# Memory-attention prologue reordered to start with the value projection, and GQA/neighbourhood PV steps merged over pairs of units

A Trainium2 kernel in Tile, reviewed for correctness before it was run.

## The reference

~~~python
import math
import jax, jax.numpy as jnp
from jax import lax
import numpy as np
D_MODEL = 1024
BATCH = 1
SEQ = 512
DEPTH = 1
GRID_W = 64
HEAD_DIM = 64
NA_HEADS = 8
NA_KH_MAX = 8
NA_KW = 16
NA_QBLK = 16
NA_BAND = 2 * NA_KW
NA_W = NA_HEADS * HEAD_DIM
GQA_HEADS = 8
GQA_KV_HEADS = 2
GQA_QBLK = 128
ROPE_THETA = 10000.0
GQA_Q_W = GQA_HEADS * HEAD_DIM
GQA_KV_W = GQA_KV_HEADS * HEAD_DIM
MEM_TOKENS = 256
MEM_HEADS = 4
MEM_HEAD_DIM = 128
MEM_W = MEM_HEADS * MEM_HEAD_DIM
N_BRANCH = 3
BRANCH_WIDTH = 512
GATE_W = N_BRANCH * D_MODEL
IN_W = 3 * NA_W + GQA_Q_W + 2 * GQA_KV_W + MEM_W + GATE_W
N_EXPERTS = 16
EC_CAPACITY_FACTOR = 2
D_FF_EXPERT = 1024
LN_EPS = 1e-5
RMS_EPS = 1e-6
DN_ALPHA = (2 * DEPTH) ** 0.25
DN_BETA = (8 * DEPTH) ** -0.25
NEG_INF = -1e30
kernel_name = "hybrid_natten_gqa_mem_ec_moe_deepnorm"
def _split_points():
    sizes = (NA_W, NA_W, NA_W, GQA_Q_W, GQA_KV_W, GQA_KV_W, MEM_W)
    return tuple(int(v) for v in np.cumsum(sizes))
def layer_norm(x, g, b):
    xf = x.astype(jnp.float32)
    mu = jnp.mean(xf, axis=-1, keepdims=True)
    var = jnp.mean(jnp.square(xf - mu), axis=-1, keepdims=True)
    return ((xf - mu) * lax.rsqrt(var + LN_EPS) * g.astype(jnp.float32) + b.astype(jnp.float32)).astype(x.dtype)
def rms_norm(x, g):
    xf = x.astype(jnp.float32)
    ms = jnp.mean(jnp.square(xf), axis=-1, keepdims=True)
    return (xf * lax.rsqrt(ms + RMS_EPS) * g.astype(jnp.float32)).astype(x.dtype)
def axial_rope_tables(seq_len):
    t = jnp.arange(seq_len)
    row = (t // GRID_W).astype(jnp.float32)
    col = (t % GRID_W).astype(jnp.float32)
    half = HEAD_DIM // 2
    inv = ROPE_THETA ** (-jnp.arange(0, half, 2, dtype=jnp.float32) / half)
    ang = jnp.concatenate([row[:, None] * inv, col[:, None] * inv], axis=-1)
    return jnp.cos(ang), jnp.sin(ang)
def apply_rope(x, cos, sin):
    xf = x.astype(jnp.float32)
    x1, x2 = xf[..., 0::2], xf[..., 1::2]
    c, s = cos[None, :, None, :], sin[None, :, None, :]
    out = jnp.stack([x1 * c - x2 * s, x1 * s + x2 * c], axis=-1).reshape(x.shape)
    return out.astype(x.dtype)
def neighbourhood_attention(q, k, v, rpb):
    S, H, dh = q.shape
    rows = S // GRID_W
    kh = min(NA_KH_MAX, rows)
    ncb = GRID_W // NA_QBLK
    qg = q.reshape(rows, ncb, NA_QBLK, H, dh)
    kg = k.reshape(rows, GRID_W, H, dh)
    vg = v.reshape(rows, GRID_W, H, dh)
    r = jnp.arange(rows)
    row_start = jnp.clip(r - kh // 2, 0, rows - kh)
    key_rows = row_start[:, None] + jnp.arange(kh)
    cb = jnp.arange(ncb)
    band_start = jnp.clip(cb * NA_QBLK - NA_KW // 2, 0, GRID_W - NA_BAND)
    key_cols = band_start[:, None] + jnp.arange(NA_BAND)
    ri = key_rows[:, None, :, None]
    ci = key_cols[None, :, None, :]
    k_blk = kg[ri, ci]
    v_blk = vg[ri, ci]
    qcol = cb[:, None] * NA_QBLK + jnp.arange(NA_QBLK)
    col_start = jnp.clip(qcol - NA_KW // 2, 0, GRID_W - NA_KW)
    kc = key_cols[:, None, :]
    in_win = (kc >= col_start[:, :, None]) & (kc < col_start[:, :, None] + NA_KW)
    dr = key_rows - r[:, None]
    dc = jnp.clip(kc - qcol[:, :, None] + NA_KW - 1, 0, 2 * NA_KW - 2)
    bias = rpb[:, (dr + NA_KH_MAX - 1)[:, None, None, :, None], dc[None, :, :, None, :]]
    scores = jnp.einsum('rcqhd,rckwhd->hrcqkw', qg, k_blk,
                        preferred_element_type=jnp.float32) * (1.0 / math.sqrt(dh))
    scores = jnp.where(in_win[None, None, :, :, None, :], scores + bias.astype(jnp.float32), NEG_INF)
    p = jax.nn.softmax(scores, axis=(-2, -1))
    out = jnp.einsum('hrcqkw,rckwhd->rcqhd', p.astype(v.dtype), v_blk)
    return out.reshape(S, H * dh)
def gqa_attention(q, k, v, q_gain, k_gain, cos, sin):
    q = apply_rope(rms_norm(q, q_gain), cos, sin)
    k = apply_rope(rms_norm(k, k_gain), cos, sin)
    B, S, Hq, dh = q.shape
    hkv = k.shape[2]
    grp = Hq // hkv
    nblk = S // GQA_QBLK
    qb = q.reshape(B, nblk, GQA_QBLK, hkv, grp, dh).transpose(1, 0, 3, 4, 2, 5)
    scale = 1.0 / math.sqrt(dh)
    def block(qi):
        s = jnp.einsum('bkgqd,bskd->bkgqs', qi, k, preferred_element_type=jnp.float32) * scale
        p = jax.nn.softmax(s, axis=-1)
        return jnp.einsum('bkgqs,bskd->bqkgd', p.astype(v.dtype), v)
    out = lax.map(block, qb)
    return out.transpose(1, 0, 2, 3, 4, 5).reshape(B, S, Hq * dh)
def memory_attention(q, mk, mv):
    B, S, H, dm = q.shape
    s = jnp.einsum('bshd,bmhd->bhsm', q, mk, preferred_element_type=jnp.float32) * (1.0 / math.sqrt(dm))
    p = jax.nn.softmax(s, axis=-1)
    return jnp.einsum('bhsm,bmhd->bshd', p.astype(mv.dtype), mv).reshape(B, S, H * dm)
def expert_choice_ffn(x, w_router, w_gate_up, w_down):
    B, T, D = x.shape
    cap = EC_CAPACITY_FACTOR * T // N_EXPERTS
    logits = jnp.einsum('btd,de->bte', x, w_router, preferred_element_type=jnp.float32)
    aff = jax.nn.softmax(logits, axis=-1)
    gate, idx = lax.top_k(jnp.swapaxes(aff, 1, 2), cap)
    bidx = jnp.arange(B)[:, None, None]
    xs = x[bidx, idx]
    h = jnp.einsum('becd,edf->becf', xs, w_gate_up)
    hg, hu = jnp.split(h, 2, axis=-1)
    ye = jnp.einsum('becf,efd->becd', jax.nn.silu(hg) * hu, w_down)
    ye = ye * gate[..., None].astype(ye.dtype)
    return jnp.zeros_like(x).at[bidx, idx].add(ye)
def setup_inputs(seed: int = 0) -> dict:
    key = jax.random.key(seed)
    ks = jax.random.split(key, 20)
    def nrm(k, shape, scale):
        return jax.random.normal(k, shape, jnp.float32) * scale
    return {
        "x": nrm(ks[0], (BATCH, SEQ, D_MODEL), 1.0),
        "mem": nrm(ks[1], (BATCH, MEM_TOKENS, D_MODEL), 1.0),
        "w_in": nrm(ks[2], (DEPTH, D_MODEL, IN_W), D_MODEL ** -0.5),
        "b_gate": nrm(ks[3], (DEPTH, GATE_W), 0.1),
        "na_rpb": nrm(ks[4], (DEPTH, NA_HEADS, 2 * NA_KH_MAX - 1, 2 * NA_KW - 1), 0.05),
        "gqa_q_gain": 1.0 + nrm(ks[5], (DEPTH, HEAD_DIM), 0.1),
        "gqa_k_gain": 1.0 + nrm(ks[6], (DEPTH, HEAD_DIM), 0.1),
        "w_mem_kv": nrm(ks[7], (DEPTH, D_MODEL, 2 * MEM_W), D_MODEL ** -0.5),
        "w_branch": nrm(ks[8], (DEPTH, N_BRANCH, BRANCH_WIDTH, D_MODEL), BRANCH_WIDTH ** -0.5),
        "w_out": nrm(ks[9], (DEPTH, D_MODEL, D_MODEL), D_MODEL ** -0.5 * DN_BETA),
        "ln1_g": 1.0 + nrm(ks[10], (DEPTH, D_MODEL), 0.1),
        "ln1_b": nrm(ks[11], (DEPTH, D_MODEL), 0.02),
        "w_router": nrm(ks[12], (DEPTH, D_MODEL, N_EXPERTS), D_MODEL ** -0.5),
        "w_gate_up": nrm(ks[13], (DEPTH, N_EXPERTS, D_MODEL, 2 * D_FF_EXPERT), D_MODEL ** -0.5),
        "w_down": nrm(ks[14], (DEPTH, N_EXPERTS, D_FF_EXPERT, D_MODEL), D_FF_EXPERT ** -0.5 * DN_BETA),
        "ln2_g": 1.0 + nrm(ks[15], (DEPTH, D_MODEL), 0.1),
        "ln2_b": nrm(ks[16], (DEPTH, D_MODEL), 0.02),
    }
def reference(x, mem, w_in, b_gate, na_rpb, gqa_q_gain, gqa_k_gain, w_mem_kv, w_branch, w_out,
              ln1_g, ln1_b, w_router, w_gate_up, w_down, ln2_g, ln2_b):
    B, S, D = x.shape
    M = mem.shape[1]
    cos, sin = axial_rope_tables(S)
    for l in range(DEPTH):
        z = jnp.einsum('bsd,df->bsf', x, w_in[l])
        q_na, k_na, v_na, q_g, k_g, v_g, q_m, gate_logits = jnp.split(z, _split_points(), axis=-1)
        rpb = na_rpb[l]
        y_na = lax.map(lambda qkv: neighbourhood_attention(qkv[0], qkv[1], qkv[2], rpb),
                       (q_na.reshape(B, S, NA_HEADS, HEAD_DIM),
                        k_na.reshape(B, S, NA_HEADS, HEAD_DIM),
                        v_na.reshape(B, S, NA_HEADS, HEAD_DIM)))
        y_gqa = gqa_attention(q_g.reshape(B, S, GQA_HEADS, HEAD_DIM),
                              k_g.reshape(B, S, GQA_KV_HEADS, HEAD_DIM),
                              v_g.reshape(B, S, GQA_KV_HEADS, HEAD_DIM),
                              gqa_q_gain[l], gqa_k_gain[l], cos, sin)
        mkv = jnp.einsum('bmd,df->bmf', mem, w_mem_kv[l])
        mk, mv = jnp.split(mkv, 2, axis=-1)
        y_mem = memory_attention(q_m.reshape(B, S, MEM_HEADS, MEM_HEAD_DIM),
                                 mk.reshape(B, M, MEM_HEADS, MEM_HEAD_DIM),
                                 mv.reshape(B, M, MEM_HEADS, MEM_HEAD_DIM))
        branches = jnp.stack([y_na, y_gqa, y_mem], axis=2)
        proj = jnp.einsum('bsgk,gkd->bsgd', branches, w_branch[l])
        gates = jax.nn.sigmoid(gate_logits + b_gate[l]).reshape(B, S, N_BRANCH, D)
        merged = jnp.sum(gates * proj, axis=2)
        mix = jnp.einsum('bsd,de->bse', merged, w_out[l])
        x = layer_norm(DN_ALPHA * x + mix, ln1_g[l], ln1_b[l])
        ffn = expert_choice_ffn(x, w_router[l], w_gate_up[l], w_down[l])
        x = layer_norm(DN_ALPHA * x + ffn, ln2_g[l], ln2_b[l])
    return x
_drawn_inputs = setup_inputs
def setup_inputs(seed=0):
    import zlib
    import numpy as np
    out = dict(_drawn_inputs(seed))
    spreads = {}
    factors = {'b_gate': 8.0,
     'na_rpb': 26.693,
     'gqa_q_gain': 8.0,
     'gqa_k_gain': 8.0,
     'ln1_b': 2.799,
     'ln2_b': 2.869}
    for name, (base, spread) in spreads.items():
        noise = np.random.default_rng([zlib.crc32(name.encode()), seed]).standard_normal(out[name].shape)
        drawn = base * np.exp(spread * noise) if base else spread * noise
        out[name] = __import__('jax').numpy.asarray(drawn.astype(out[name].dtype))
    for name, factor in factors.items():
        out[name] = (out[name] * factor).astype(out[name].dtype)
    return out
~~~

## The kernel before

This version passed the check below.

Parts that the change does not touch are left out, as marked.

~~~python
import math
from contextlib import ExitStack
import concourse.bass as bass
import concourse.tile as tile
from concourse import mybir
from concourse.masks import make_identity
from concourse._compat import with_exitstack
F32 = mybir.dt.float32
F32R = mybir.dt.float32r
F16 = mybir.dt.float16
I32 = mybir.dt.int32
AF = mybir.ActivationFunctionType
ALU = mybir.AluOpType
AX = mybir.AxisListType
PSUM = bass.MemoryType.PSUM
P = 128
D = 1024
S = 512
KD = 8
NT = 4
NEXP = 16
CAP = 64
DN_ALPHA = 2.0 ** 0.25
LN_EPS = 1e-5
RMS_EPS = 1e-6
NEG = -1e30
RSQRT_SEED = float(0x5F3759DF)
N_UNITS = 74
RING = (("Q2", 2), ("Q1", 2), ("Q5", 2), ("Q7", 2), ("Q4", 2), ("Q3", 2), ("Q6", 2), ("raw", 1), ("Q9", 2), ("VS", 1),
        ("G1", 2), ("M", 2))
ROUNDS = {"raw": 1, "G1": 2, "VS": 2}
N_SINGLE = 10
FULL = 36
X_SCALE = 1024.0
A_SCALE = 16384.0
# ... lines 36 to 62 left out
def layer_kernel(ctx: ExitStack, tc: tile.TileContext, xt, xn, first0, wu, bgate, rpb, gains, wrt,
# ... lines 64 to 69 left out
    cp = ctx.enter_context(tc.tile_pool(name="cp", bufs=1))
    rp = ctx.enter_context(tc.tile_pool(name="rp", bufs=1))
    sp = ctx.enter_context(tc.tile_pool(name="sp", bufs=4))
    ps = ctx.enter_context(tc.tile_pool(name="ps", bufs=1, space=PSUM))
    ctx.enter_context(tc.manual_schedule())
    def R(tag, shape, name, dt=F32, bufs=None):
        return rp.tile(shape, dt, name=name, tag=tag, bufs=bufs)
    PS_BUFS = {"mm": 3, "S": 2, "T": 2, "Y": 1}
    def PB(tag, name, shape=(P, 512)):
        return ps.tile(list(shape), F32, name=name, tag=tag, bufs=PS_BUFS[tag])
    def small(shape, name, dt=F32, bufs=2):
        return sp.tile(shape, dt, name=name, tag=name, bufs=bufs)
    def hi_lo(hi, lo, src, ref=None):
        nc.scalar.copy(hi, src)
        hi = hi if ref is None else ref
        nc.vector.tensor_tensor(lo, src, hi.bitcast(F32), op=ALU.subtract)
    def rsqrt(y, v, hv, a):
        nc.vector.tensor_scalar(y.bitcast(I32), v.bitcast(I32), -0.5, RSQRT_SEED, op0=ALU.mult, op1=ALU.add)
# ... lines 88 to 92 left out
    def rsqrt_col(var, scale):
# ... lines 94 to 100 left out
        return y
    twins = {}
    att = []
    def twin(tag):
        if tag not in twins:
            if tag == "raw":
                t = R("raw", [P, 2, 1024], "raw_twin")
            else:
                if not att:
                    att.append(R("Q7", [P, 4, 1024], "att_twin"))
                t = att[0][:, 0:2] if tag == "P" else att[0][:, 2:4]
            twins[tag] = [t, 0]
        t = twins[tag]
        t[1] += 1
        return t[0][:, (t[1] - 1) % 2]
    los = R("Q9", [P, 4, 1024], "los", F32R)
    NV = 30
    wide_v = []
    def home(i):
        if NV + 2 <= i < NV + 4:
            if not wide_v:
                wide_v.append(R("Q3", [P, 4, 1024], "whl_v", F32R))
            j = 2 * (i - NV - 2)
            return wide_v[0][:, j], wide_v[0][:, j + 1]
        i = (i - 2 * (i >= NV + 4) - NV) % 3
        return los[:, 3] if i == 2 else R("hi", [P, 1024], f"whi{i}", F32R, bufs=2), los[:, i]
    class Stream:
        AHEAD_DMA = 2
        def __init__(self):
            self.nd = 0
            self.ns = 0
            self.used = 0
            self.raw = {}
            self.hl = {}
        def _dma(self):
            i = self.nd
            if 2 <= i < 10:
                if i in (2, 6):
                    self.wide = R("Q4" if i == 2 else "Q5", [P, 4, 1024], f"raw{i}")
                t = self.wide[:, (i - 2) % 4]
            else:
                t = twin("raw")
            nc.sync.dma_start(t, wu[i])
            self.raw[i] = t
            self.nd += 1
            for f in after.pop(i, ()):
                f()
        def _split(self):
            i = self.ns
            if i >= self.nd:
                self._dma()
            raw = self.raw.pop(i)
            if i == N_UNITS - 1:
                both = R("VS", [P, 2, 1024], "wlast", F32R)
                hi, lo = both[:, 0], both[:, 1]
            else:
                hi, lo = home(i)
            hi_lo(hi, lo, raw)
            self.hl[i] = (hi, lo)
            self.ns += 1
        def prefetch(self, n=2):
            while self.ns < min(N_UNITS, self.used + n):
                self._split()
            while self.nd < min(N_UNITS, self.ns + self.AHEAD_DMA):
                self._dma()
        def take(self, n=1):
            while self.ns < self.used + n:
                self._split()
            r = [self.hl.pop(self.used + j) for j in range(n)]
            self.used += n
            return r
    after = {}
    ws = Stream()
    fr = R("Q2", [P, 4, 768], "first")
    fh = R("M", [P, 4, 768], "firsth", F32R)
    fl = R("Q6", [P, 4, 768], "firstl", F32R)
    def first_part(t, k, o, n):
        return t[:, k // 2, o + (k % 2) * n:o + (k % 2) * n + n]
    class Mem:
        def __init__(self, t):
            self.t = t
        def __getitem__(self, ix):
            r = first_part(self.t, ix[1], 0, 256)
            return r[:, ix[2]] if len(ix) > 2 else r
    memh, meml = Mem(fh), Mem(fl)
    xh = R("G0", [P, KD, S], "xh", F32R)
    xl = R("G1", [P, KD, S], "xl", F32R)
    xr = R("Q1", [P, KD, S], "xr")
    def load_x(c):
        nc.sync.dma_start(xr[:, 2 * c:2 * c + 2], xt[:, 2 * c:2 * c + 2])
    for i in range(4):
        nc.sync.dma_start(fr[:, i], first0[:, i])
    ws.nd = 1
    for _ in range(5):
        ws._dma()
    for c in range(4):
        load_x(c)
        ws._dma()
    for i in range(4):
        hi_lo(fh[:, i], fl[:, i], fr[:, i])
    ws.hl[0] = None
    ws.ns = 1
    def split_x(c):
        hi_lo(xh[:, 2 * c:2 * c + 2], xl[:, 2 * c:2 * c + 2], xr[:, 2 * c:2 * c + 2])
    ident = cp.tile([P, P], F32, name="ident")
    make_identity(nc, ident)
    warm = PB("Y", "warm")
    for _ in range(9):
        nc.tensor.matmul(warm[:, :P], ident, ident, start=True, stop=True)
    consts = R("oh", [P, 504], "consts")
    csn_t = consts[:, :256].rearrange("p (m a i) -> p m a i", m=NT, a=2)
    nc.sync.dma_start(csn_t, csn)
    gain_t = consts[:, 256:384].rearrange("p (a d) -> p a d", a=2)
    nc.sync.dma_start(gain_t, bass.AP(tensor=gains.tensor, offset=gains.offset, ap=[[0, P], [64, 2], [1, 64]]))
    nc.gpsimd.tensor_scalar(gain_t[:, 0], gain_t[:, 0], 0.125, None, op0=ALU.mult)
    mask_t = consts[:, 384:480].rearrange("p (a d) -> p a d", a=3)
    nc.sync.dma_start(mask_t, nmask)
    bg_t = consts[:, 480:504]
    nc.sync.dma_start(bg_t, bgate)
    nc.gpsimd.tensor_scalar(bg_t, bg_t, 0.5, None, op0=ALU.mult)
    iota_t = cp.tile([P, CAP], F32, name="iota_t")
    nc.sync.dma_start(iota_t, iota)
    wr_t = cp.tile([P, KD, NEXP], F32, name="wr_t")
    nc.sync.dma_start(wr_t, wrt)
    lnT = cp.tile([P, 5, KD], F32, name="lnT")
    nc.sync.dma_start(lnT[:, :2], lnt)
    gb_s, gb_c, gb_t = (cp.tile([15, n], F32, name="gb_" + k)[:, :1] for k, n in (("s", 1), ("c", 1), ("t", 33)))
    pairs = cp.tile([P, 2, 64], F32, name="pairs")
    gsel = cp.tile([15, 4], F32R, name="gsel")
    nc.vector.tensor_reduce(gb_s, ident[:15, 9:15], axis=AX.X, op=ALU.add)
    nc.vector.tensor_scalar(gb_c, gb_s, -2.0, 1.0, op0=ALU.mult, op1=ALU.add)
    for i, (a, b) in enumerate(((7, 13), (8, 14), (0, 9))):
        nc.vector.tensor_tensor(gsel[:, i:i + 1], ident[:15, a:a + 1], ident[:15, b:b + 1], op=ALU.add)
    nc.vector.tensor_tensor(gb_t, ident[:15, 3:4], ident[:15, 11:12], op=ALU.add)
    nc.vector.tensor_tensor(gsel[:, 2:3], gsel[:, 2:3].bitcast(F32), gb_t, op=ALU.add)
    nc.vector.tensor_tensor(gb_t, ident[:15, 1:2], ident[:15, 10:11], op=ALU.add)
    for i in (4, 12):
        nc.vector.tensor_tensor(gsel[:, 3:4] if i == 12 else gb_t, gb_t, ident[:15, i:i + 1], op=ALU.add)
    gT = cp.tile([P, KD], F32, name="gT")
    nc.gpsimd.tensor_scalar(gT, lnT[:, 0], 1.0 / X_SCALE, None, op0=ALU.mult)
    def t_piece(acc, whi, wlo, rh, rl, nk):
        for k in range(nk):
# ... lines 243 to 245 left out
            nc.tensor.matmul(acc, w_l, rh[:, k], start=False, stop=(k == nk - 1))
    def t_unit(acc, u, rh, rl, low_last=False):
        h = u[0].rearrange("p (k c) -> p k c", k=KD)
        lo = u[1].rearrange("p (k c) -> p k c", k=KD)
        if low_last:
            for k in range(KD):
                nc.tensor.matmul(acc, h[:, k], rh[:, k], start=(k == 0), stop=False)
                nc.tensor.matmul(acc, h[:, k], rl[:, k], start=False, stop=False)
            for k in range(KD):
                nc.tensor.matmul(acc, lo[:, k], rh[:, k], start=False, stop=(k == KD - 1))
            return
        t_piece(acc, lambda k: h[:, k], lambda k: lo[:, k], rh, rl, KD)
    def n_chunk(acc, us, ah, al, m, hooks={}):
        c = slice(m * P, (m + 1) * P)
        for k in range(KD):
            hooks.get(k, lambda: None)()
            h = us[k // 4][0].rearrange("p (k c) -> p k c", k=4)[:, k % 4]
            lo = us[k // 4][1].rearrange("p (k c) -> p k c", k=4)[:, k % 4]
            nc.tensor.matmul(acc, ah[:, k, c], h, start=(k == 0), stop=False)
            nc.tensor.matmul(acc, ah[:, k, c], lo, start=False, stop=False)
            nc.tensor.matmul(acc, al[:, k, c], h, start=False, stop=(k == KD - 1))
    def wide_part(acc, u, kp, ah, al, m):
        c = slice(m * P, (m + 1) * P)
        h, lo = (x.rearrange("p (k c) -> p k c", k=2) for x in u)
        for k in range(2):
            kk = 2 * kp + k
            nc.tensor.matmul(acc, ah[:, kk, c], h[:, k], start=(kk == 0), stop=False)
            nc.tensor.matmul(acc, ah[:, kk, c], lo[:, k], start=False, stop=False)
            nc.tensor.matmul(acc, al[:, kk, c], h[:, k], start=False, stop=(kk == KD - 1))
    def spin(n):
        for _ in range(n):
            nc.tensor.matmul(warm[:, :P], ident, ident, start=True, stop=True)
    def first_unit(acc):
        for i in range(4):
            ks = (2 * i, 2 * i + 1)
            spin(1)
            for k in ks:
                nc.tensor.matmul(acc, first_part(fh, k, 512, P), memh[:, k], start=(k == 0), stop=False)
            spin(2)
            for k in ks:
                nc.tensor.matmul(acc, first_part(fh, k, 512, P), meml[:, k], start=False, stop=False)
                nc.tensor.matmul(acc, first_part(fl, k, 512, P), memh[:, k], start=False, stop=(k == KD - 1))
    ST = {}
    def g_mem():
        zz = R("Q3", [P, 4, 1024], "mkvzs")
        ST["A5"] = zz[:, 0:2]
        ST["A6"] = zz[:, 2:4]
        mk = ST["A5"][:, 0].rearrange("p (h t) -> p h t", h=4)
        mv = ST["A6"][:, 0].rearrange("p (m f) -> p m f", m=2)
        qm = R("Q2", [P, 4, S], "qmT")
        ST.update(mkT=mk, mv=mv, qmT=qm)
        def k_item(h):
            u, = ws.take()
            ws.prefetch()
            acc = PB("mm", f"mk{h}")
            if h == 0:
                first_unit(acc[:, :256])
            else:
                t_unit(acc[:, :256], u, memh, meml, h == 1)
            if h >= 2:
                split_x(h - 2)
            yield
            nc.vector.tensor_copy(mk[:, h], acc[:, :256])
        def q_item(h):
            u, = ws.take()
            ws.prefetch()
            acc = PB("mm", f"qm{h}")
            t_unit(acc, u, xh, xl)
            yield
            nc.scalar.activation(qm[:, h], acc, AF.Copy, scale=1.0 / math.sqrt(128.0))
        def v_items():
            accs = [PB("mm", f"mv{m}") for m in range(2)]
            for kp in range(4):
                u, = ws.take()
                ws.prefetch()
                for m in range(2):
                    wide_part(accs[m], u, kp, memh, meml, m)
                if kp < 2:
                    split_x(2 + kp)
                yield
            for m in range(2):
                nc.scalar.copy(mv[:, m], accs[m])
        for h in range(4):
            yield from k_item(h)
        yield from v_items()
        for h in range(4):
            yield from q_item(h)
    bg = []
    def rope_stages(q, zs, nh, which):
        n = NT * nh
        z = zs.rearrange("p m (h f) -> p (m h) f", f=64)
        sqf, t = ST["rope"]
        sq = sqf[:, :n * 64].rearrange("p (g f) -> p g f", f=64)
        t = t[:, :n * 64]
# ... lines 340 to 351 left out
        def s4():
            z2 = zs.rearrange("p m (h i two) -> p m h i two", i=32, two=2)
            u2 = sqf[:, :n * 64].rearrange("p (m h i two) -> p m h i two", m=NT, i=32, two=2)
            t2 = t.rearrange("p (m h i two) -> p m h i two", m=NT, i=32, two=2)
            d2 = zr.rearrange("p (m h i two) -> p m h i two", m=NT, i=32, two=2)
            cb = csn_t[:, :, 0, None, :].to_broadcast([P, NT, nh, 32])
            sb = csn_t[:, :, 1, None, :].to_broadcast([P, NT, nh, 32])
            for i in range(2):
                nc.gpsimd.tensor_tensor(t2[:, :, :, :, i], z2[:, :, :, :, i], cb, op=ALU.mult)
                nc.gpsimd.tensor_tensor(u2[:, :, :, :, i], z2[:, :, :, :, 1 - i], sb, op=ALU.mult)
            for i, op in enumerate((ALU.subtract, ALU.add)):
# ... lines 363 to 388 left out
        if which:
            return [s1, s2, s3, s4, sk]
        return [s1, s2, s3, s4, lambda: sq_(0), lambda: sq_(1)]
    def g_gqa():
        kk = R("Q6", [P, 4, S], "kk", F32R)
        qs = R("Q4", [P, 8, S], "qs", F32R)
        ST["b01"] = b01 = R("Q5", [P, 4, 1024], "ropevg")
        b1t = b01[:, 2:4]
        vg = b1t[:, 0, :512].rearrange("p (m f) -> p m f", m=NT)
        ST.update(khh=kk[:, 0:2], klo=kk[:, 2:4], vg=vg, qs=(qs[:, 0:4], qs[:, 4:8]),
                  rope=(vs_t[:, 0], b1t[:, 1]), zr=b01[:, 0:2])
        rope = []
        for q in range(3):
            us = ws.take(2)
            zs = ST["A5" if q % 2 else "A6"][:, 1, :512 if q == 0 else 1024].rearrange("p (m c) -> p m c", m=NT)
            for m in range(NT):
                acc = PB("mm", f"gq{q}{m}")
                n_chunk(acc[:, :256], us, xh, xl, m)
                ws.prefetch(2 if m == NT - 1 else 1)
                yield
                if q == 0:
                    nc.scalar.copy(zs[:, m], acc[:, :P])
                    nc.scalar.copy(vg[:, m], acc[:, P:256])
                else:
                    nc.scalar.copy(zs[:, m], acc[:, :256])
            rope.append(rope_stages(q, zs, 2 if q == 0 else 4, 1 if q == 0 else 0))
            bg.extend(rope[q] if q == 0 else rope[q][:4] if q == 1 else [])
        a, b = rope[1:]
        bg.extend([lambda: None, a[4], b[0], a[5], b[1], b[2], b[3], lambda: None, b[4], b[5]])
    def g_na_v():
        v = ST["b01"][:, 0:2].rearrange("p a (b f) -> p (a b) f", f=S)
        ST["v_na"] = v
        us = ws.take(4)
        ws.prefetch(0)
        for m in range(NT):
            acc = PB("mm", f"nv{m}")
            for kp in range(4):
                wide_part(acc, us[kp], kp, xh, xl, m)
                if kp == 1 and m:
                    ws.prefetch((0, 1, 1, 2)[m])
                if kp % 2:
                    yield
            nc.scalar.copy(v[:, m], acc)
        vs = R("VS", [P, 3, S], "v_shift")
        ST["v_shift"] = vs
        nc.sync.dma_start(vs[0:64], v[64:128, 0:3])
        nc.sync.dma_start(vs[64:128], v[0:64, 1:4])
    def gate_piece(g, j, dst):
        u, = ws.take()
        ws.prefetch()
        acc = PB("mm", f"gate{g}{j}")
        t_unit(acc, u, xh, xl)
        return lambda: nc.scalar.activation(dst, acc, AF.Tanh, bias=bg_t[:, g * 8 + j:g * 8 + j + 1], scale=0.5)
    def proj_piece(u, jj, yh, yl, nm):
        acc = PB("mm", nm)
        h = u[0].rearrange("p (k c) -> p k c", k=4)[:, :, jj * P:(jj + 1) * P]
        lo = u[1].rearrange("p (k c) -> p k c", k=4)[:, :, jj * P:(jj + 1) * P]
        t_piece(acc, lambda k: h[:, k], lambda k: lo[:, k], yh, yl, 4)
        return acc
    def g_branch(g, first, pre=None):
        if first:
            ST["macc"] = R("M", [P, KD, S], "macc")
# ... lines 451 to 499 left out
    def g_na_gates():
        sg = R("Q4", [P, KD, S], "sg")
        ST["sg"] = sg
        for j in range(8):
            ev = gate_piece(0, j, sg[:, j])
            yield
            ev()
    def recip_norm(pt, sm, heads):
        rc = small([P, 2], "rc")
        nc.vector.reciprocal(rc, sm)
        for h in range(2):
            nc.vector.tensor_scalar(heads(h), heads(h), rc[:, h:h + 1], None, op0=ALU.mult)
    class MemUnit:
# ... lines 513 to 533 left out
        def tev(self):
            self.pt = twin("PT")[:, :512].rearrange("p (k c) -> p k c", k=4)
            nc.vector.tensor_copy(self.pt, self.t)
        def PV(self):
            self.y = PB("Y", f"my{self.hp}{self.m}", (P, 2, P))
            for h in range(2):
                hh = 2 * self.hp + h
                for kc in range(2):
                    nc.tensor.matmul(self.y[:, h], ST["mv"][:, kc, hh * P:(hh + 1) * P], self.pt[:, 2 * h + kc],
                                     start=(kc == 0), stop=(kc == 1))
        def yev(self):
            yh, yl = ST["y2"]
            d = (slice(None), slice(2 * self.hp, 2 * self.hp + 2), slice(self.m * P, (self.m + 1) * P))
            hi_lo(yh[d], yl[d], self.y)
    class GqaUnit:
        def __init__(self, hp, m):
            self.hp, self.m = hp, m
        def S(self):
            self.s = []
            for h in range(2):
                g = self.hp // 2
                tok = slice(self.m * P, (self.m + 1) * P)
                q = ST["qs"][g][:, 2 * (self.hp % 2) + h, tok]
                s = PB("S", f"gs{self.hp}{self.m}{h}")
                nc.tensor.matmul(s, q, ST["khh"][:, g], start=True, stop=False)
                nc.tensor.matmul(s, q, ST["klo"][:, g], start=False, stop=True)
                self.s.append(s)
        def soft(self):
# ... lines 562 to 564 left out
            for h in range(2):
                nc.vector.tensor_reduce(nm[:, h:h + 1], self.s[h], axis=AX.X, op=ALU.max, negate=True)
                nc.scalar.activation(self.p[:, h], self.s[h], AF.Exp, bias=nm[:, h:h + 1],
                                     accum_out=self.sm[:, h:h + 1])
        def norm(self):
            recip_norm(self.p, self.sm, lambda h: self.p[:, h])
        def T(self):
            self.t = []
            for h in range(2):
                t = PB("T", f"gt{self.hp}{self.m}{h}", (P, 4, P))
                for kc in range(4):
                    nc.tensor.transpose(t[:, kc], self.p[:, h, kc * P:(kc + 1) * P], ident)
                self.t.append(t)
        def tev(self):
            self.pt = twin("PT").rearrange("p (h k c) -> p h k c", h=2, k=4)
            nc.vector.tensor_copy(self.pt[:, 0], self.t[0])
            nc.scalar.copy(self.pt[:, 1], self.t[1])
        def PV(self):
            self.y = PB("Y", f"gy{self.hp}{self.m}")
            kvh = self.hp // 2
            for kc in range(4):
                for h in range(2):
                    nc.tensor.matmul(self.y[h * 64:h * 64 + 64, :P], ST["vg"][:, kc, kvh * 64:kvh * 64 + 64],
                                     self.pt[:, h, kc], start=(kc == 0), stop=(kc == 3))
        def yev(self):
            yh, yl = ST["y1"]
            d = (slice(None), self.hp, slice(self.m * P, (self.m + 1) * P))
            hi_lo(yh[d], yl[d], self.y[:, :P])
    def na_bias(hp):
        bf = R("bf", [P, 2, 8, 48], f"bf{hp}")
        for bq in range(2):
            for c in range(8):
                p0 = bq * 64 + c
                nc.sync.dma_start(bf[p0:p0 + 57:8], bass.AP(
                    tensor=rpb.tensor, offset=rpb.offset + 2 * hp * 8 * 63 + 15 - 8 * bq - c,
                    ap=[[64 * 63, 8], [63, 16], [1, 48]]))
        if hp % 2 == 0:
# ... lines 602 to 612 left out
    class NaUnit:
        BLK = (0, 1, 3, 4)
        def __init__(self, hp, cp2):
            self.hp, self.cp2 = hp, cp2
            self.id = f"{hp}{cp2}"
        def S(self):
            self.s = [PB("S", f"ns{self.id}{h}", (P, 2, 256)) for h in range(2)]
            for i in range(2):
                cb = 2 * self.cp2 + i
                k0 = self.BLK[cb] * 64
                q = [ST["nqk"][:, h, cb * P:(cb + 1) * P] for h in range(2)]
                for h in range(2):
                    nc.tensor.matmul(self.s[h][:, i], q[h], ST["nqk"][:, 2 + h, k0:k0 + 256], start=True, stop=False)
                for h in range(2):
                    nc.tensor.matmul(self.s[h][:, i], q[h], ST["nklo"][:, h, k0:k0 + 256], start=False, stop=True)
        def soft(self):
            self.p = twin("P").rearrange("p (h i c) -> p h i c", h=2, i=2)
# ... lines 630 to 632 left out
            for h in range(2):
                nc.vector.tensor_tensor(self.p[:, h], self.s[h], bm[:, h, self.cp2:self.cp2 + 2], op=ALU.add)
                nc.vector.tensor_reduce(nm[:, h], self.p[:, h], axis=AX.X, op=ALU.max, negate=True)
                for i in range(2):
                    nc.scalar.activation(self.p[:, h, i], self.p[:, h, i], AF.Exp, bias=nm[:, h, i:i + 1],
# ... lines 638 to 644 left out
        def T(self):
            self.t = [PB("T", f"nt{self.id}{h}", (P, 4, P)) for h in range(2)]
            for h in range(2):
                for i in range(2):
                    for kc in range(2):
                        nc.tensor.transpose(self.t[h][:, 2 * i + kc], self.p[:, h, i, kc * P:(kc + 1) * P], ident)
        def tev(self):
            self.pt = twin("PT").rearrange("p (h k c) -> p h k c", h=2, k=4)
            nc.vector.tensor_copy(self.pt[:, 0], self.t[0])
            nc.scalar.copy(self.pt[:, 1], self.t[1])
        def PV(self):
            self.y = PB("Y", f"ny{self.id}", (P, 2, 256))
            for i in range(2):
                cb = 2 * self.cp2 + i
                for kc in range(2):
                    if cb in (0, 3):
                        vt = ST["v_na"][:, (0, 0, 0, 2)[cb] + kc]
                    else:
                        vt = ST["v_shift"][:, cb - 1 + kc]
                    for h in range(2):
                        hh = 2 * self.hp + h
                        nc.tensor.matmul(self.y[h * 64:h * 64 + 64, i, :P], vt[:, hh * 64:hh * 64 + 64],
                                         self.pt[:, h, 2 * i + kc], start=(kc == 0), stop=(kc == 1))
        def yev(self):
            yh, yl = ST["y0"]
            d = (slice(None), self.hp, slice(2 * self.cp2 * P, 2 * (self.cp2 + 1) * P))
            hi_lo(yh[d].rearrange("p (i c) -> p i c", i=2), yl[d].rearrange("p (i c) -> p i c", i=2), self.y[:, :, :P])
    class Attn:
        def __init__(self):
            self.units = []
            self.pipe = [None, None]
        def add(self, us):
            self.units += us
        def step(self):
            u = self.units.pop(0) if self.units else None
            a, b = self.pipe
            if u is None and a is None and b is None:
                return False
            if u:
                u.S()
            if a:
                a.T()
            if b:
                b.PV()
            if u:
                u.soft()
            if a:
                a.tev()
            if u:
                u.norm()
            if b:
                b.yev()
            self.pipe = [u, a]
            return True
        def drain(self):
            while self.step():
                pass
    at = Attn()
    def run(gen, every=0.0, delay=0):
        acc = -every * delay
        for _ in gen:
            acc += every
            while acc >= 1.0:
                acc -= 1.0
                at.step()
            if bg:
                bg.pop(0)()
    class Ring:
        def __init__(self):
# ... lines 714 to 718 left out
        def load(self):
            tag, h, keys = self.blocks[self.n]
            n = len(keys)
            src = wx[self.row:self.row + P * n].rearrange("(p j) (h c) -> p (j h) c", j=n, h=2)
            if tag == "X":
                key, = keys
                g = [R("bf", [P, 512], "wxa"), R("tmp", [P, 512], "wxb", bufs=2)]
                u = R("gb", [P, D], "wxc")
                nc.sync.dma_start(u, src[:, 1])
                nc.sync.dma_start(g[1], src[:, 0, 512:])
                nc.sync.dma_start(g[0], src[:, 0, :512])
# ... lines 730 to 752 left out
        def done(self, *key):
            tag, h = self.at[key]
            self.busy.discard((tag, h))
            if self.n == len(self.blocks):
                if not self.busy & {(tag, 0), (tag, 1)}:
                    self.free_at_end.append(tag)
                return
            while self.n < len(self.blocks):
                tag, h, keys = self.blocks[self.n]
                if self.busy & {(tag, h + j) for j in range(len(keys))}:
                    break
                self.load()
    ring = Ring()
    for i in range(4):
        after[N_UNITS - 14 + 2 * i] = [lambda: ring.more(4)]
    vs_t = R("VS", [P, 2, 1024], "ropesq")
    run(g_mem())
    dump("mkT", ST["mkT"])
    ym = R("Q1", [P, 8, S], "ym", F32R)
    ST["y2"] = (ym[:, 0:4], ym[:, 4:8])
    at.add([MemUnit(hp, m) for hp in range(2) for m in range(NT)])
    run(g_gqa(), 0.85)
    at.drain()
    dump("ymh", ST["y2"][0].bitcast(F32))
    yg = R("Q2", [P, 8, S], "yg", F32R)
    ST["y1"] = (yg[:, 0:4], yg[:, 4:8])
    at.add([GqaUnit(hp, m) for hp in range(4) for m in range(NT)])
    bg.extend([lambda: None, lambda: None])
    run(g_branch(2, True), 1.0, 3)
    run(g_na_v(), 1.0)
    at.drain()
    na_bias(0)
    run(g_na_qk(0))
    at.add([NaUnit(0, i) for i in range(2)])
    dump("vg", ST["vg"]); dump("v_na", ST["v_na"])
    dump("ygh", ST["y1"][0].bitcast(F32))
    yn = R("Q3", [P, 8, S], "yn", F32R)
    ST["y0"] = (yn[:, 0:4], yn[:, 4:8])
    def between(jp):
        while at.units:
            at.step()
        if jp < 3:
            na_bias(jp + 1)
            yield from g_na_qk(jp + 1)
            at.add([NaUnit(jp + 1, i) for i in range(2)])
    run(g_branch(1, False, between), 0.5)
    wtmp = R("bf", [P, 6, 64], "wtmp")
    wb_t = wtmp[:, 0:2].rearrange("p a (k e) -> p (a k) e", e=NEXP)
# ... lines 801 to 805 left out
    tri_d = cp.tile([P, P], F16, name="tri_d")
    ones_h = cp.tile([P, P], F16, name="ones_h")
# ... lines 808 to 826 left out
    aff = cp.tile([P, NT, NEXP], F32, name="aff")
# ... lines 828 to 873 left out
    top = cp.tile([48, 64], F32, name="top")
# ... lines 875 to 879 left out
    XT, LG = {}, {}
# ... lines 881 to 965 left out
    XH, XL = xhl[:, 0], xhl[:, 1]
    def wo_part(acc, m, u, kp, c, n, last):
        h, lo = (x.rearrange("p (k c) -> p k c", k=2) for x in u)
        tok = slice(m * P, (m + 1) * P)
# ... lines 970 to 1063 left out
    cut = cp.tile([NEXP, NEXP], F32, name="cut")[:, :1]
# ... lines 1065 to 1068 left out
    msk = cp.tile([P, NT, 2, NEXP], F16, name="msk")
# ... lines 1070 to 1086 left out
    aff3 = cp.tile([P, NT, NEXP, 3], F16, name="aff3")
# ... lines 1088 to 1090 left out
    OH, XS, GW = {}, {}, {}
# ... lines 1092 to 1143 left out
    GU, HT, YP = {}, {}, {}
    homes = []
    def gate_up(e, ks):
        qd, i = divmod(e, 4)
        if ks[0] == 0:
# ... lines 1149 to 1216 left out
    GT = {}
# ... lines 1218 to 1236 left out
    ACC = {}
# ... lines 1238 to 1242 left out
    GB = []
# ... lines 1244 to 1290 left out
    FIN = []
# ... lines 1292 to 1304 left out
    XX = []
# ... lines 1306 to 1354 left out
    OUT = []
# ... lines 1356 to 1555 left out
def _prep(inp):
# ... lines 1557 to 1560 left out
    w_in = np.asarray(inp["w_in"])[0]
    w_mem = np.asarray(inp["w_mem_kv"])[0]
    w_br = np.asarray(inp["w_branch"])[0]
    w_out = np.asarray(inp["w_out"])[0]
    def tu(w, c):
        return w[:, c:c + 128].reshape(8, 128, 128).swapaxes(0, 1).reshape(128, 1024)
    def nu(w, c, h):
        return w[h * 512:(h + 1) * 512, c:c + 256].reshape(4, 128, 256).swapaxes(0, 1).reshape(128, 1024)
    def wide(w, c, kp):
        return w[kp * 256:(kp + 1) * 256, c:c + 512].reshape(2, 128, 512).swapaxes(0, 1).reshape(128, 1024)
    def pu(g, jp):
        return w_br[g][:, jp * 256:(jp + 1) * 256].reshape(4, 128, 256).swapaxes(0, 1).reshape(128, 1024)
    gate = lambda g, j: tu(w_in, 2816 + g * 1024 + j * 128)
    mk = lambda h: [tu(w_mem, h * 128)]
    qm = lambda h: [tu(w_in, 2304 + h * 128)]
    units = mk(0) + mk(1) + mk(2) + mk(3) + [wide(w_mem, 512, kp) for kp in range(4)] + qm(0) + qm(1) + qm(2) + qm(3)
    units += [nu(w_in, 1536 + q * 256, h) for q in (2, 0, 1) for h in range(2)]
    for jp in range(4):
        units += [gate(2, 2 * jp), gate(2, 2 * jp + 1), pu(2, jp)]
    units += [wide(w_in, 1024, kp) for kp in range(4)]
    qk = lambda hp: [tu(w_in, hp * 128), tu(w_in, 512 + hp * 128)]
    units += qk(0)
    for jp in range(4):
        units += [gate(1, 2 * jp), gate(1, 2 * jp + 1), pu(1, jp)]
        if jp < 3:
            units += qk(jp + 1)
    units += [gate(0, j) for j in range(8)]
    units += [pu(0, jp) for jp in range(4)]
    units += [wide(w_out, o * 512, kp) for o in range(2) for kp in range(4)]
    assert len(units) == N_UNITS
    t = np.arange(512)
    b, r, c = t // 64, (t // 8) % 8, t % 8
    orig = r * 64 + b * 8 + c
    inv = (f(10000.0) ** (-np.arange(0, 32, 2, dtype=f) / f(32))).astype(f)
    ang = np.concatenate([r.astype(f)[:, None] * inv, (b * 8 + c).astype(f)[:, None] * inv], -1).astype(f)
    csn = np.stack([np.cos(ang), np.sin(ang)], 1).astype(f)
    csn = csn.reshape(4, 128, 2, 32).swapaxes(0, 1)
    p = np.arange(128)
    s = 8 * (p // 64) + p % 8
    nmask = np.zeros((128, 3, 32), f)
    for ty in range(3):
        v = -8 * ty + np.arange(32)[None, :]
        lo = s - 8
        lo = np.maximum(lo, 0) if ty == 0 else (np.minimum(lo, 0) if ty == 2 else lo)
        ok = (v >= lo[:, None]) & (v < lo[:, None] + 16)
        nmask[:, ty] = np.where(ok, 0.0, NEG)
    before = (orig[:, None] <= orig[None, :]).astype(np.float16)
    tri = np.stack([before[:128, 128:256], before[128:256, :128], before[:128, :128]])
    rpbp = np.zeros((8, 15, 63), f)
    rpbp[:, :, 16:47] = np.asarray(inp["na_rpb"])[0]
    rpbr = np.stack([rpbp[:, 7 - rr:15 - rr] for rr in range(8)])
    memt = np.asarray(inp["mem"])[0].T.reshape(8, 128, 256).swapaxes(0, 1)
    return {
        "xt": xp.T.reshape(8, 128, 512).swapaxes(0, 1),
        "xn": xp.reshape(4, 128, 1024).swapaxes(0, 1),
        "first0": np.concatenate([memt.reshape(128, 4, 512), units[0].reshape(128, 4, 256)], -1),
        "wu": np.stack(units),
        "bgate": np.asarray(inp["b_gate"])[0].reshape(24, 128).T,
        "rpb": rpbr,
        "gains": np.stack([np.asarray(inp["gqa_q_gain"])[0], np.asarray(inp["gqa_k_gain"])[0]]),
        "wrt": np.asarray(inp["w_router"])[0].reshape(8, 128, 16).swapaxes(0, 1),
        "lnp": _norm_rows(*(np.asarray(inp[n])[0] for n in ("ln1_g", "ln1_b", "ln2_g", "ln2_b"))),
        "lnt": np.stack([np.asarray(inp[n])[0].reshape(8, 128).T for n in ("ln1_g", "ln1_b")], 1),
        "wx": _expert_rows(np.asarray(inp["w_gate_up"])[0], np.asarray(inp["w_down"])[0]),
        "csn": csn, "nmask": nmask, "tri": tri,
        "iota": np.broadcast_to(np.arange(1, 65, dtype=f), (128, 64)),
    }
_ORDER = ("xt", "xn", "first0", "wu", "bgate", "rpb", "gains", "wrt", "lnp", "lnt", "wx", "csn", "nmask", "tri", "iota")
def kernel(**inputs):
    import numpy as np
    import concourse.bacc as bacc
    from concourse.bass_utils import run_bass_kernel_spmd
    nc = bacc.Bacc("TRN2", target_bir_lowering=False, num_devices=1, dynamic_dma_scratch_size=1024)
    prep = _prep(inputs)
    arrays, args = {}, []
    for name in _ORDER:
        a = np.ascontiguousarray(prep[name])
        arrays[f"in_{name}"] = a
        args.append(nc.dram_tensor(f"in_{name}", a.shape, mybir.dt.from_np(a.dtype), kind="ExternalInput").ap())
    args.append(nc.dram_tensor("out_0", (128, 4, 1024), F32, kind="ExternalOutput").ap())
    with tile.TileContext(nc) as tc:
        layer_kernel(tc, *args)
    r = run_bass_kernel_spmd(nc, [arrays], core_ids=[0])
    o = r.results[0]["out_0"].swapaxes(0, 1).reshape(8, 8, 8, 1024).swapaxes(0, 1)
    return np.ascontiguousarray(o.reshape(1, 512, 1024))
~~~

## The change

The kernel should start useful matmuls sooner. The first four DMAs now carry memory chunks 0–3 plus the first two value-weight units. The first two row chunks are multiplied in plain fp32 straight from the landing tile, so no hi/lo split stands in front of them, and the key projections follow the value projection.
In attention, two consecutive GQA or neighbourhood units share one PV step and one evacuation, so there are fewer matmuls and fewer copies out of PSUM. Rope stages and the attention start move one slot later to match.

~~~diff
--- before.py
+++ after.py
@@ -112,8 +112,11 @@
             twins[tag] = [t, 0]
         t = twins[tag]
         t[1] += 1
         return t[0][:, (t[1] - 1) % 2]
+    def both_pt(pattern, **kw):
+        assert twins["PT"][1] % 2 == 0
+        return twins["PT"][0].rearrange(pattern, **kw)
     los = R("Q9", [P, 4, 1024], "los", F32R)
     NV = 30
     wide_v = []
     def home(i):
@@ -170,43 +173,46 @@
             self.used += n
             return r
     after = {}
     ws = Stream()
-    fr = R("Q2", [P, 4, 768], "first")
-    fh = R("M", [P, 4, 768], "firsth", F32R)
-    fl = R("Q6", [P, 4, 768], "firstl", F32R)
-    def first_part(t, k, o, n):
-        return t[:, k // 2, o + (k % 2) * n:o + (k % 2) * n + n]
+    fr = R("Q2", [P, 4096], "first")
+    fh = R("M", [P, 4096], "firsth", F32R)
+    fl = R("Q6", [P, 4096], "firstl", F32R)
+    def mem_at(t, k):
+        c = 768 * k if k < 4 else 2048 + 256 * k
+        return t[:, c:c + 256]
+    def first_w(t, k):
+        return t[:, 768 * k + 256:768 * k + 768]
+    def first_split(a, b):
+        hi_lo(fh[:, a:b], fl[:, a:b], fr[:, a:b])
     class Mem:
         def __init__(self, t):
             self.t = t
         def __getitem__(self, ix):
-            r = first_part(self.t, ix[1], 0, 256)
+            r = mem_at(self.t, ix[1])
             return r[:, ix[2]] if len(ix) > 2 else r
     memh, meml = Mem(fh), Mem(fl)
     xh = R("G0", [P, KD, S], "xh", F32R)
     xl = R("G1", [P, KD, S], "xl", F32R)
     xr = R("Q1", [P, KD, S], "xr")
     def load_x(c):
         nc.sync.dma_start(xr[:, 2 * c:2 * c + 2], xt[:, 2 * c:2 * c + 2])
-    for i in range(4):
-        nc.sync.dma_start(fr[:, i], first0[:, i])
-    ws.nd = 1
-    for _ in range(5):
+    for a, b in ((0, 768), (768, 1536), (1536, 2304), (2304, 3072), (3072, 4096)):
+        nc.sync.dma_start(fr[:, a:b], first0[:, a:b])
+    ws.nd = 2
+    for _ in range(4):
         ws._dma()
     for c in range(4):
         load_x(c)
         ws._dma()
-    for i in range(4):
-        hi_lo(fh[:, i], fl[:, i], fr[:, i])
-    ws.hl[0] = None
-    ws.ns = 1
+    ws.hl[0] = ws.hl[1] = None
+    ws.ns = 2
     def split_x(c):
         hi_lo(xh[:, 2 * c:2 * c + 2], xl[:, 2 * c:2 * c + 2], xr[:, 2 * c:2 * c + 2])
     ident = cp.tile([P, P], F32, name="ident")
     make_identity(nc, ident)
     warm = PB("Y", "warm")
-    for _ in range(9):
+    for _ in range(7):
         nc.tensor.matmul(warm[:, :P], ident, ident, start=True, stop=True)
     consts = R("oh", [P, 504], "consts")
     csn_t = consts[:, :256].rearrange("p (m a i) -> p m a i", m=NT, a=2)
     nc.sync.dma_start(csn_t, csn)
@@ -271,21 +277,23 @@
             kk = 2 * kp + k
             nc.tensor.matmul(acc, ah[:, kk, c], h[:, k], start=(kk == 0), stop=False)
             nc.tensor.matmul(acc, ah[:, kk, c], lo[:, k], start=False, stop=False)
             nc.tensor.matmul(acc, al[:, kk, c], h[:, k], start=False, stop=(kk == KD - 1))
-    def spin(n):
-        for _ in range(n):
-            nc.tensor.matmul(warm[:, :P], ident, ident, start=True, stop=True)
-    def first_unit(acc):
-        for i in range(4):
-            ks = (2 * i, 2 * i + 1)
-            spin(1)
-            for k in ks:
-                nc.tensor.matmul(acc, first_part(fh, k, 512, P), memh[:, k], start=(k == 0), stop=False)
-            spin(2)
-            for k in ks:
-                nc.tensor.matmul(acc, first_part(fh, k, 512, P), meml[:, k], start=False, stop=False)
-                nc.tensor.matmul(acc, first_part(fl, k, 512, P), memh[:, k], start=False, stop=(k == KD - 1))
+    def first_rows(accs):
+        for k in range(2):
+            for m in range(2):
+                nc.tensor.matmul(accs[m], mem_at(fr, k)[:, m * P:m * P + P], first_w(fr, k), start=(k == 0), stop=False)
+        for k in range(2, 4):
+            for a, b in ((fh, fh), (fl, fh), (fh, fl)):
+                for m in range(2):
+                    nc.tensor.matmul(accs[m], mem_at(a, k)[:, m * P:m * P + P], first_w(b, k), start=False, stop=False)
+    def late_rows(accs, u, kp):
+        h, lo = (x.rearrange("p (k c) -> p k c", k=2) for x in u)
+        for a, b in ((memh, h), (meml, h), (memh, lo)):
+            for k in range(2):
+                for m in range(2):
+                    nc.tensor.matmul(accs[m], a[:, 2 * kp + k, m * P:m * P + P], b[:, k], start=False,
+                                     stop=(kp == 3 and k == 1 and b is lo))
     ST = {}
     def g_mem():
         zz = R("Q3", [P, 4, 1024], "mkvzs")
         ST["A5"] = zz[:, 0:2]
@@ -297,14 +305,10 @@
         def k_item(h):
             u, = ws.take()
             ws.prefetch()
             acc = PB("mm", f"mk{h}")
-            if h == 0:
-                first_unit(acc[:, :256])
-            else:
-                t_unit(acc[:, :256], u, memh, meml, h == 1)
-            if h >= 2:
-                split_x(h - 2)
+            t_unit(acc[:, :256], u, memh, meml)
+            split_x(h)
             yield
             nc.vector.tensor_copy(mk[:, h], acc[:, :256])
         def q_item(h):
             u, = ws.take()
@@ -314,21 +318,26 @@
             yield
             nc.scalar.activation(qm[:, h], acc, AF.Copy, scale=1.0 / math.sqrt(128.0))
         def v_items():
             accs = [PB("mm", f"mv{m}") for m in range(2)]
-            for kp in range(4):
+            ws.take(2)
+            for a, b in ((1536, 2304), (2304, 3072), (3072, 4096)):
+                first_split(a, b)
+            first_rows(accs)
+            yield
+            for kp in range(2, 4):
+                ws.prefetch(1)
+                if kp == 3:
+                    hi_lo(*(t[:, :1536].rearrange("p (k c) -> p k c", k=2)[:, :, :256] for t in (fh, fl, fr)))
+                    ws.prefetch(2)
                 u, = ws.take()
-                ws.prefetch()
-                for m in range(2):
-                    wide_part(accs[m], u, kp, memh, meml, m)
-                if kp < 2:
-                    split_x(2 + kp)
+                late_rows(accs, u, kp)
                 yield
             for m in range(2):
                 nc.scalar.copy(mv[:, m], accs[m])
+        yield from v_items()
         for h in range(4):
             yield from k_item(h)
-        yield from v_items()
         for h in range(4):
             yield from q_item(h)
     bg = []
     def rope_stages(q, zs, nh, which):
@@ -413,9 +422,9 @@
                     nc.scalar.copy(zs[:, m], acc[:, :256])
             rope.append(rope_stages(q, zs, 2 if q == 0 else 4, 1 if q == 0 else 0))
             bg.extend(rope[q] if q == 0 else rope[q][:4] if q == 1 else [])
         a, b = rope[1:]
-        bg.extend([lambda: None, a[4], b[0], a[5], b[1], b[2], b[3], lambda: None, b[4], b[5]])
+        bg.extend([lambda: None, lambda: None, a[4], b[0], a[5], b[1], b[2], b[3], lambda: None, b[4], b[5]])
     def g_na_v():
         v = ST["b01"][:, 0:2].rearrange("p a (b f) -> p (a b) f", f=S)
         ST["v_na"] = v
         us = ws.take(4)
@@ -578,19 +587,20 @@
         def tev(self):
             self.pt = twin("PT").rearrange("p (h k c) -> p h k c", h=2, k=4)
             nc.vector.tensor_copy(self.pt[:, 0], self.t[0])
             nc.scalar.copy(self.pt[:, 1], self.t[1])
-        def PV(self):
-            self.y = PB("Y", f"gy{self.hp}{self.m}")
+        def PV(self, nxt):
+            self.y = PB("Y", f"gy{self.hp}{self.m}", (P, 2, 256))[:, 0]
             kvh = self.hp // 2
+            pt = both_pt("p u (h k c) -> p h k u c", h=2, k=4)
             for kc in range(4):
                 for h in range(2):
-                    nc.tensor.matmul(self.y[h * 64:h * 64 + 64, :P], ST["vg"][:, kc, kvh * 64:kvh * 64 + 64],
-                                     self.pt[:, h, kc], start=(kc == 0), stop=(kc == 3))
+                    nc.tensor.matmul(self.y[h * 64:h * 64 + 64], ST["vg"][:, kc, kvh * 64:kvh * 64 + 64],
+                                     pt[:, h, kc], start=(kc == 0), stop=(kc == 3))
         def yev(self):
             yh, yl = ST["y1"]
-            d = (slice(None), self.hp, slice(self.m * P, (self.m + 1) * P))
-            hi_lo(yh[d], yl[d], self.y[:, :P])
+            d = (slice(None), self.hp, slice(self.m * P, (self.m + 2) * P))
+            hi_lo(yh[d], yl[d], self.y)
     def na_bias(hp):
         bf = R("bf", [P, 2, 8, 48], f"bf{hp}")
         for bq in range(2):
             for c in range(8):
@@ -651,25 +661,24 @@
         def tev(self):
             self.pt = twin("PT").rearrange("p (h k c) -> p h k c", h=2, k=4)
             nc.vector.tensor_copy(self.pt[:, 0], self.t[0])
             nc.scalar.copy(self.pt[:, 1], self.t[1])
-        def PV(self):
-            self.y = PB("Y", f"ny{self.id}", (P, 2, 256))
-            for i in range(2):
-                cb = 2 * self.cp2 + i
+        def PV(self, nxt):
+            self.y = PB("Y", f"ny{self.id}", (P, 4, P))
+            for cb in range(4):
+                pt = (self, nxt)[cb // 2].pt
                 for kc in range(2):
                     if cb in (0, 3):
                         vt = ST["v_na"][:, (0, 0, 0, 2)[cb] + kc]
                     else:
                         vt = ST["v_shift"][:, cb - 1 + kc]
                     for h in range(2):
                         hh = 2 * self.hp + h
-                        nc.tensor.matmul(self.y[h * 64:h * 64 + 64, i, :P], vt[:, hh * 64:hh * 64 + 64],
-                                         self.pt[:, h, 2 * i + kc], start=(kc == 0), stop=(kc == 1))
+                        nc.tensor.matmul(self.y[h * 64:h * 64 + 64, cb], vt[:, hh * 64:hh * 64 + 64],
+                                         pt[:, h, 2 * (cb % 2) + kc], start=(kc == 0), stop=(kc == 1))
         def yev(self):
             yh, yl = ST["y0"]
-            d = (slice(None), self.hp, slice(2 * self.cp2 * P, 2 * (self.cp2 + 1) * P))
-            hi_lo(yh[d].rearrange("p (i c) -> p i c", i=2), yl[d].rearrange("p (i c) -> p i c", i=2), self.y[:, :, :P])
+            hi_lo(yh[:, self.hp], yl[:, self.hp], self.y.rearrange("p b c -> p (b c)"))
     class Attn:
         def __init__(self):
             self.units = []
             self.pipe = [None, None]
@@ -679,23 +688,28 @@
             u = self.units.pop(0) if self.units else None
             a, b = self.pipe
             if u is None and a is None and b is None:
                 return False
+            two = len(b or ()) == 2
+            if two:
+                b[0].PV(b[1])
             if u:
                 u.S()
             if a:
                 a.T()
-            if b:
-                b.PV()
+            if b and isinstance(b[0], MemUnit):
+                b[0].PV()
+                two = True
             if u:
                 u.soft()
             if a:
                 a.tev()
             if u:
                 u.norm()
-            if b:
-                b.yev()
-            self.pipe = [u, a]
+            if two:
+                b[0].yev()
+                b = None
+            self.pipe = [u, (b or []) + [a] if a else b]
             return True
         def drain(self):
             while self.step():
                 pass
@@ -777,9 +791,9 @@
     yg = R("Q2", [P, 8, S], "yg", F32R)
     ST["y1"] = (yg[:, 0:4], yg[:, 4:8])
     at.add([GqaUnit(hp, m) for hp in range(4) for m in range(NT)])
     bg.extend([lambda: None, lambda: None])
-    run(g_branch(2, True), 1.0, 3)
+    run(g_branch(2, True), 1.0, 4)
     run(g_na_v(), 1.0)
     at.drain()
     na_bias(0)
     run(g_na_qk(0))
@@ -1572,9 +1586,9 @@
         return w_br[g][:, jp * 256:(jp + 1) * 256].reshape(4, 128, 256).swapaxes(0, 1).reshape(128, 1024)
     gate = lambda g, j: tu(w_in, 2816 + g * 1024 + j * 128)
     mk = lambda h: [tu(w_mem, h * 128)]
     qm = lambda h: [tu(w_in, 2304 + h * 128)]
-    units = mk(0) + mk(1) + mk(2) + mk(3) + [wide(w_mem, 512, kp) for kp in range(4)] + qm(0) + qm(1) + qm(2) + qm(3)
+    units = [wide(w_mem, 512, kp) for kp in range(4)] + mk(0) + mk(1) + mk(2) + mk(3) + qm(0) + qm(1) + qm(2) + qm(3)
     units += [nu(w_in, 1536 + q * 256, h) for q in (2, 0, 1) for h in range(2)]
     for jp in range(4):
         units += [gate(2, 2 * jp), gate(2, 2 * jp + 1), pu(2, jp)]
     units += [wide(w_in, 1024, kp) for kp in range(4)]
@@ -1612,9 +1626,10 @@
     memt = np.asarray(inp["mem"])[0].T.reshape(8, 128, 256).swapaxes(0, 1)
     return {
         "xt": xp.T.reshape(8, 128, 512).swapaxes(0, 1),
         "xn": xp.reshape(4, 128, 1024).swapaxes(0, 1),
-        "first0": np.concatenate([memt.reshape(128, 4, 512), units[0].reshape(128, 4, 256)], -1),
+        "first0": np.concatenate([np.concatenate([memt[:, :4], np.concatenate(units[:2], 1).reshape(128, 4, 512)], -1).reshape(128, 3072),
+                                  memt[:, 4:].reshape(128, 1024)], 1),
         "wu": np.stack(units),
         "bgate": np.asarray(inp["b_gate"])[0].reshape(24, 128).T,
         "rpb": rpbr,
         "gains": np.stack([np.asarray(inp["gqa_q_gain"])[0], np.asarray(inp["gqa_k_gain"])[0]]),
~~~

## The check

The check is the build for the chip, then a run in the instruction-level simulator with its race detector on. The run must end, and the outputs must be finite and agree with the reference within bounds. The ways it can end:

A. it passes
B. a data race: two accesses to the same memory (SBUF, PSUM or DRAM) that nothing orders, a PSUM bank conflict among them
C. a semaphore race: a wait that different increments can meet, or an increment or clear that is not ordered with a wait and can change what the wait sees
D. deadlock or hang: instructions wait on each other for ever, whether the build finds the cycle, the simulator stops, or the run times out
E. NaN or inf turns up in an output or on the way
F. wrong values: finite, but they differ from the reference by more than the check allows
G. a read of memory that was never written or still holds another tile's data, or an access out of bounds
H. the build refuses the kernel: no space, an operand or instruction that the hardware rules do not allow, or a check of the builder such as low-precision accumulation
I. the chip stops the program with an error

## The review, before the run

**Layout of `first0`.** Four blocks of 768 hold 256 memory tokens and 512 weights each, then 1024 columns hold memory chunks 4–7. `mem_at` gives 768k for k<4 and 3072..3840 for k=4..7, ending at 4096. `first_w` gives 768k+256..768k+768. `wide` stores p, k, c, so joining `units[:2]` gives row chunks 0–3 in order. The five DMAs cover 0..4096.

**Uninitialised reads.** Weight columns of chunks 0 and 1 in `fh`/`fl` are never written. Only `first_rows` uses those weights, and it reads `fr` for k<2. Memory columns of chunks 0 and 1 are split in the `kp == 3` branch, before any `k_item`. Chunks 2–7 come from the three `first_split` calls. Safe.

**Stream counts.** `ws.nd = 2`, then 4+4 DMAs load units 2–9 into the Q4 and Q5 quarters, so `nd` is 10 as before. Unit 2 goes to `los[:, 3]`/`los[:, 2]`, unit 3 to a `hi` tile and `los[:, 0]`, unit 4 to a `hi` tile and `los[:, 1]`. Unit 6 reuses unit 3's home, and its split is emitted in `k_item(0)`, after `late_rows` for unit 3. From there at most three units are live on three homes. The raw twin now starts at unit 10; `nd <= ns + 2` keeps its two halves apart.

**PSUM in `v_items`.** Start is set only at k=0. Stop falls on `kp == 3 and k == 1 and b is lo`, the last matmul for each `m`. F32 and F32R matmuls mix in one group, but both accumulate in fp32. Two of three `mm` slots are held, and the copies out precede `mk0`.

**Q2 reuse.** `qm = R("Q2", ...)` is now called before the last reads of `fr`. The slot is taken at the first write, in `q_item(0)`, after every read of `fr`. Safe. Sizes: `fr`, `fh` and `fl` grow to 4096 floats. `yg` and `macc` already need that on Q2 and M. Q6 is listed with two ring halves like the other 4096-float tags.

**Pipeline pairing.** Step s issues S of unit s. PV of units 2n and 2n+1 comes at the start of step 2n+3, before `a.tev()` overwrites the PT half of unit 2n. The `both_pt` count at that point is 8+2n+2, always even, so unit 2n is in half 0. MemUnit still runs PV one unit at a time. There are 16 GQA units and four pairs of NA units, so `drain` never meets a lone `b`. The last unit finishes at the same step as before.

**Y bank.** It has one buffer, with PV and `yev` in the same step. GQA writes all 256 columns on both partition halves; NA writes all four blocks. The h groups sit in different quadrants. The NA groups complete one after another, so a later start clears only bits of finished groups, not data, as the PSUM page of the Trainium skill states.

**Rope against GQA.** One leftover item (`a[3]`) precedes two empties, so `a[4]` runs at yield 4 and the first step at yield 5. `a[5]` runs at 6 against unit 4 at 9, `b[4]` at 11 against unit 8 at 13, `b[5]` at 12 against unit 12 at 17. `v_na` overwrites `zr`, so `g_branch(2)` needs about ten yields or more. It takes 12 weight units, so this very likely holds, though its body is not shown.

**Numerics.** Chunks 0–1 in plain fp32 are no worse than the three-term split.

**Least trusted.** The GQA PV matmul has a moving operand of shape [128, 2, 128] and a two-dimensional output of [64, 256]. The element counts agree and u, c order matches the token order. No other visible matmul differs in rank, so a strict shape check in the builder would refuse it.

Chances: A 86%, B 2%, C 1%, D 2%, E 1%, F 3%, G 1%, H 4%, I 0%.

Forecast: A.

## The result

The version passed the check. It also gave the right result on a Trainium2 chip.

## Why

No run with a part left out is shown, so the account below comes from the lines. The pass and the correct chip result agree with it but test no slip alone.

**Pairing and the PT halves.** Step s issues unit s. Unit 0's `tev` falls in step 1 and unit 1's in step 2, and `self.pipe = [u, (b or []) + [a] if a else b]` makes the pair complete for step 3. There `b[0].PV(b[1])` stands in front of `a.tev()`, and it is unit 2's `tev` that takes PT half 0 again. Eight `MemUnit` calls of `twin("PT")` come first, so the count at GQA pair n is 8 + 2n + 2. That is even, so `assert twins["PT"][1] % 2 == 0` holds and `u` in the rearranged view follows token order. An odd number of earlier calls would trip the assertion at build time. A GQA PV placed behind `a.tev()` would meet an odd count whenever `a` is unit 2n+2 and trip the same assertion. The NA PV has no such assertion and, if `a` were unit 2n+2 there, would read unit 2n+2 in place of unit 2n (neither was run).

**Drain.** There are 16 GQA units and two NA units per head pair, so no single unit stays behind in `b`. The last unit's PV falls two steps after its S, as before. An odd unit left at a drain would never get its PV, because `two` needs length 2, and `drain` would loop for ever during the build, because `b` never becomes None (not run).

**The Y bank.** In the NA PV, `cb` is the outer loop and `kc` is inside it, so each group ends before the next `start` in its own quadrants. The two `h` groups occupy different quadrants. The page "PSUM — Partial Sum Buffer" of the Trainium skill says a first matmul clears the accumulate bits of its bank and quadrants and keeps the data. With `kc` outside `cb`, later starts would clear open groups and their second matmul would overwrite the first (not run).

**Partly split first tile.** Weight columns of chunks 0 and 1 are never written in `fh` or `fl`. `first_rows` takes those two chunks from `fr` only. Their memory columns are split in the `kp == 3` branch, before the first `k_item` reads `memh[:, 0]`. Without that line the key projections would read unwritten bytes.

**Q2.** `qm = R("Q2", ...)` now precedes the last reads of `fr` in code. A tile gets its slot at its first write, which is the evacuation in `q_item(0)`. All reads of `fr` come earlier. A write to `qm` ahead of a read of `fr` would ask for the slot while `fr` still needs it (not run).

**Stream.** `ws.nd = 2` plus 4 + 4 loads gives 10, matching the range `2 <= i < 10`. Units 2, 3 and 4 take the three homes. Unit 5 reuses unit 2's and unit 6 reuses unit 3's; both are split in `k_item(0)`, after both `late_rows` calls. `units` on the host was reordered with the generator, so each take still gets the weights it expects.

**Accumulation in `v_items`.** `start` occurs once per bank, at k=0. `b is lo` with `kp == 3` and `k == 1` marks the last matmul of each.

**Rope.** One leftover stage and two empty ones put `a[4]` at yield 4. The delay of 4 puts the first GQA step at yield 5. Both moved by one, so their distance is kept.

**Not settled.** The body of `g_branch` is left out. The last rope stage needs twelve pops, and `g_na_v` overwrites `zr` after its second yield, so at least ten yields of `g_branch(2, True)` are needed; the pass agrees with that but does not show the number. Which heads `sq_(0)` and `sq_(1)` write is also left out. The build accepted the [128, 2, 128] moving operand with a [64, 256] output. No timing is shown, so whether the change gains speed is open.

## On a chip

The chip run gave the right result, but the number of runs is not stated. A simulator pass alone does not prove that no two engines meet in one PSUM bank and quadrant on silicon, where the page "PSUM — Partial Sum Buffer" of the Trainium skill says the hardware reports an error and does not arbitrate. That rests on the skill page; here the code keeps each Y tile's PV and `yev` in one step with a single buffer, and Tile supplies the semaphores.

## The review in hindsight

The forecast of A was right. The deciding step was the pipeline trace: "PV of units 2n and 2n+1 comes at the start of step 2n+3, before `a.tev()` overwrites the PT half of unit 2n", joined with the even count of earlier `twin("PT")` calls. It closed the widest risk, because the new GQA product reads both halves at once.

The column map of `first0` and the remark on the unwritten weight columns closed the second risk by listing every reader of chunks 0 and 1. The Q2 remark rightly rested on slots being given at the first write.

The place named as least trusted, the differing ranks in the GQA PV matmul, turned out to be accepted by the build. No printed line could have settled that. The `g_branch` yield count was properly left as likely, since its body is left out.

## What to carry to other kernels

When a pipeline stage is changed to consume two units at once, count the buffer halves from the first use in the whole kernel, and check that the joint reader stands in code before the writer that reuses the first half. Check also that every drain is reached with an even number of units to pair. When a split or copy is dropped for part of a tile, list each later reader of that part and find the line that writes what it reads.
